# Weight-remainder splits moved from VectorE to GpSimd during the S5 scan, with batched setup powers and a single M1 store

A Trainium2 kernel in raw Bass, reviewed for correctness before it was run.

## The reference

~~~python
import math
import jax, jax.numpy as jnp
from jax import lax
import numpy as np
D_MODEL = 2048
BATCH = 1
SEQ = 1024
DEPTH = 1
CHUNK = 64
EPS = 1e-6
S5_WIDTH = D_MODEL // 2
S5_GROUP = 16
S5_GROUPS = S5_WIDTH // S5_GROUP
S5_STATE = 64
S5_DT_MIN = 1e-3
S5_DT_MAX = 1e-1
RET_HEADS = 8
RET_WIDTH = D_MODEL // 2
RET_V_HEAD = RET_WIDTH // RET_HEADS
RET_QK_HEAD = RET_V_HEAD // 2
RET_QK = RET_HEADS * RET_QK_HEAD
ROPE_BASE = 10000.0
COL_SIZES = (S5_WIDTH, S5_WIDTH, RET_QK, RET_QK, RET_WIDTH, RET_WIDTH, D_MODEL, D_MODEL)
IN_COLS = 2 * S5_WIDTH + 2 * RET_QK + 2 * RET_WIDTH + 2 * D_MODEL
SPLIT_IDX = (S5_WIDTH,
             2 * S5_WIDTH,
             2 * S5_WIDTH + RET_QK,
             2 * S5_WIDTH + 2 * RET_QK,
             2 * S5_WIDTH + 2 * RET_QK + RET_WIDTH,
             2 * S5_WIDTH + 2 * RET_QK + 2 * RET_WIDTH,
             2 * S5_WIDTH + 2 * RET_QK + 2 * RET_WIDTH + D_MODEL)
kernel_name = "hybrid_s5_retention_gated_block"
def rms_norm(x, gain):
    xf = x.astype(jnp.float32)
    y = xf * lax.rsqrt(jnp.mean(xf * xf, axis=-1, keepdims=True) + EPS)
    return (y * gain.astype(jnp.float32)).astype(x.dtype)
def s5_mixer(u, lam_re, lam_im, log_step, b_re, b_im, c_re, c_im, d_skip, w_glu, b_glu):
    bsz, seq, _ = u.shape
    f32 = jnp.float32
    uf = u.astype(f32).reshape(bsz, seq, S5_GROUPS, S5_GROUP)
    lr = lam_re.astype(f32)
    li = lam_im.astype(f32)
    step = jnp.exp(log_step.astype(f32))[:, None]
    mag = jnp.exp(lr * step)
    ang = li * step
    ab_re = mag * jnp.cos(ang)
    ab_im = mag * jnp.sin(ang)
    den = lr * lr + li * li
    nr = ab_re - 1.0
    f_re = (nr * lr + ab_im * li) / den
    f_im = (ab_im * lr - nr * li) / den
    br = b_re.astype(f32)
    bi = b_im.astype(f32)
    bb_re = f_re[..., None] * br - f_im[..., None] * bi
    bb_im = f_re[..., None] * bi + f_im[..., None] * br
    bu_re = jnp.einsum('blgh,gph->blgp', uf, bb_re)
    bu_im = jnp.einsum('blgh,gph->blgp', uf, bb_im)
    a_re = jnp.broadcast_to(ab_re, bu_re.shape)
    a_im = jnp.broadcast_to(ab_im, bu_re.shape)
    def combine(e1, e2):
        a1r, a1i, b1r, b1i = e1
        a2r, a2i, b2r, b2i = e2
        return (a2r * a1r - a2i * a1i,
                a2r * a1i + a2i * a1r,
                a2r * b1r - a2i * b1i + b2r,
                a2r * b1i + a2i * b1r + b2i)
    _, _, xr, xi = lax.associative_scan(combine, (a_re, a_im, bu_re, bu_im), axis=1)
    y = (jnp.einsum('blgp,ghp->blgh', xr, c_re.astype(f32))
         - jnp.einsum('blgp,ghp->blgh', xi, c_im.astype(f32))
         + d_skip.astype(f32).reshape(S5_GROUPS, S5_GROUP) * uf)
    y = y.reshape(bsz, seq, S5_WIDTH)
    g = jax.nn.gelu(y)
    out = g * jax.nn.sigmoid(g @ w_glu.astype(f32) + b_glu.astype(f32))
    return out.astype(u.dtype)
def rotary(t, seq):
    d = t.shape[-1]
    inv = ROPE_BASE ** (-jnp.arange(0, d, 2, dtype=jnp.float32) / d)
    pos = jnp.arange(seq, dtype=jnp.float32)
    angle = pos[:, None] * inv[None, :]
    cos = jnp.cos(angle)[None, :, None, :]
    sin = jnp.sin(angle)[None, :, None, :]
    t1, t2 = t[..., : d // 2], t[..., d // 2:]
    return jnp.concatenate([t1 * cos - t2 * sin, t1 * sin + t2 * cos], axis=-1)
def retention(q, k, v):
    bsz, seq, _ = q.shape
    f32 = jnp.float32
    n = seq // CHUNK
    qh = rotary(q.astype(f32).reshape(bsz, seq, RET_HEADS, RET_QK_HEAD), seq)
    kh = rotary(k.astype(f32).reshape(bsz, seq, RET_HEADS, RET_QK_HEAD), seq) * (RET_QK_HEAD ** -0.5)
    vh = v.astype(f32).reshape(bsz, seq, RET_HEADS, RET_V_HEAD)
    qc = qh.reshape(bsz, n, CHUNK, RET_HEADS, RET_QK_HEAD)
    kc = kh.reshape(bsz, n, CHUNK, RET_HEADS, RET_QK_HEAD)
    vc = vh.reshape(bsz, n, CHUNK, RET_HEADS, RET_V_HEAD)
    log_g = jnp.log1p(-jnp.exp2(-5.0 - jnp.arange(RET_HEADS, dtype=f32)))
    idx = jnp.arange(CHUNK, dtype=f32)
    dmat = jnp.exp(jnp.abs(idx[:, None] - idx[None, :])[None] * log_g[:, None, None])
    scores = jnp.einsum('bnihd,bnjhd->bnhij', qc, kc) * dmat
    inner = jnp.einsum('bnhij,bnjhe->bnihe', scores, vc)
    zeta = jnp.exp((CHUNK - 1.0 - idx)[None, :] * log_g[:, None])
    kv = jnp.einsum('bnjhd,hj,bnjhe->bnhde', kc, zeta, vc)
    chunk_decay = jnp.exp(CHUNK * log_g)[None, :, None, None]
    def step(state, kv_i):
        return state * chunk_decay + kv_i, state
    init = jnp.zeros((bsz, RET_HEADS, RET_QK_HEAD, RET_V_HEAD), f32)
    _, prev = lax.scan(step, init, jnp.moveaxis(kv, 1, 0))
    prev = jnp.moveaxis(prev, 0, 1)
    xi = jnp.exp((idx + 1.0)[None, :] * log_g[:, None])
    cross = jnp.einsum('bnihd,bnhde,hi->bnihe', qc, prev, xi)
    o = (inner + cross).reshape(bsz, seq, RET_HEADS, RET_V_HEAD)
    o = o * lax.rsqrt(jnp.mean(o * o, axis=-1, keepdims=True) + EPS)
    return o.reshape(bsz, seq, RET_WIDTH).astype(q.dtype)
def setup_inputs(seed: int = 0) -> dict:
    key = jax.random.key(seed)
    ks = jax.random.split(key, 20)
    f32 = jnp.float32
    nrm = lambda k, s: jax.random.normal(k, s, f32)
    x = nrm(ks[0], (BATCH, SEQ, D_MODEL))
    norm_pre = 1.0 + 0.01 * nrm(ks[1], (DEPTH, D_MODEL))
    w_in = nrm(ks[2], (DEPTH, D_MODEL, IN_COLS)) * D_MODEL ** -0.5
    lam_re = -0.5 + 0.01 * nrm(ks[3], (DEPTH, S5_GROUPS, S5_STATE))
    lam_im = (math.pi * jnp.arange(S5_STATE, dtype=f32))[None, None, :] + 0.01 * nrm(ks[4], (DEPTH, S5_GROUPS, S5_STATE))
    log_step = jax.random.uniform(ks[5], (DEPTH, S5_GROUPS), f32, math.log(S5_DT_MIN), math.log(S5_DT_MAX))
    s5_b_re = nrm(ks[6], (DEPTH, S5_GROUPS, S5_STATE, S5_GROUP)) * (2 * S5_GROUP) ** -0.5
    s5_b_im = nrm(ks[7], (DEPTH, S5_GROUPS, S5_STATE, S5_GROUP)) * (2 * S5_GROUP) ** -0.5
    s5_c_re = nrm(ks[8], (DEPTH, S5_GROUPS, S5_GROUP, S5_STATE)) * (2 * S5_STATE) ** -0.5
    s5_c_im = nrm(ks[9], (DEPTH, S5_GROUPS, S5_GROUP, S5_STATE)) * (2 * S5_STATE) ** -0.5
    s5_d = nrm(ks[10], (DEPTH, S5_WIDTH))
    w_glu = nrm(ks[11], (DEPTH, S5_WIDTH, S5_WIDTH)) * S5_WIDTH ** -0.5
    b_glu = 0.01 * nrm(ks[12], (DEPTH, S5_WIDTH))
    w_proj_s5 = nrm(ks[13], (DEPTH, S5_WIDTH, D_MODEL)) * S5_WIDTH ** -0.5
    w_proj_ret = nrm(ks[14], (DEPTH, RET_WIDTH, D_MODEL)) * RET_WIDTH ** -0.5
    w_out = nrm(ks[15], (DEPTH, D_MODEL, D_MODEL)) * D_MODEL ** -0.5
    norm_post = 1.0 + 0.01 * nrm(ks[16], (DEPTH, D_MODEL))
    return {"x": x, "norm_pre": norm_pre, "w_in": w_in, "lam_re": lam_re, "lam_im": lam_im,
            "log_step": log_step, "s5_b_re": s5_b_re, "s5_b_im": s5_b_im, "s5_c_re": s5_c_re,
            "s5_c_im": s5_c_im, "s5_d": s5_d, "w_glu": w_glu, "b_glu": b_glu,
            "w_proj_s5": w_proj_s5, "w_proj_ret": w_proj_ret, "w_out": w_out, "norm_post": norm_post}
def reference(x, norm_pre, w_in, lam_re, lam_im, log_step, s5_b_re, s5_b_im, s5_c_re, s5_c_im,
              s5_d, w_glu, b_glu, w_proj_s5, w_proj_ret, w_out, norm_post):
    for l in range(DEPTH):
        h = rms_norm(x, norm_pre[l])
        proj = h @ w_in[l]
        u_s, z_s, q, k, v, z_r, gl_s, gl_r = jnp.split(proj, SPLIT_IDX, axis=-1)
        y_s = s5_mixer(u_s, lam_re[l], lam_im[l], log_step[l], s5_b_re[l], s5_b_im[l],
                       s5_c_re[l], s5_c_im[l], s5_d[l], w_glu[l], b_glu[l]) * jax.nn.silu(z_s)
        y_r = retention(q, k, v) * jax.nn.silu(z_r)
        m = (jax.nn.sigmoid(gl_s) * (y_s @ w_proj_s5[l])
             + jax.nn.sigmoid(gl_r) * (y_r @ w_proj_ret[l]))
        x = x + rms_norm(m @ w_out[l], norm_post[l])
    return x
_drawn_inputs = setup_inputs
def setup_inputs(seed=0):
    import zlib
    import numpy as np
    out = dict(_drawn_inputs(seed))
    spreads = {}
    factors = {'norm_pre': 10.707,
     'lam_re': 64.0,
     'lam_im': 17.397,
     'log_step': 18.164,
     's5_b_re': 34.561,
     's5_b_im': 33.483,
     's5_c_re': 34.828,
     's5_c_im': 35.524,
     'b_glu': 28.37,
     'norm_post': 46.858}
    for name, (base, spread) in spreads.items():
        noise = np.random.default_rng([zlib.crc32(name.encode()), seed]).standard_normal(out[name].shape)
        drawn = base * np.exp(spread * noise) if base else spread * noise
        out[name] = __import__('jax').numpy.asarray(drawn.astype(out[name].dtype))
    for name, factor in factors.items():
        out[name] = (out[name] * factor).astype(out[name].dtype)
    return out
~~~

## The kernel before

This version passed the check below.

Parts that the change does not touch are left out, as marked.

~~~python
import math
from contextlib import ExitStack
import numpy as np
import concourse.bass as bass
from concourse import mybir
F32 = mybir.dt.float32
F32R = mybir.dt.float32r
I32 = mybir.dt.int32
ALU = mybir.AluOpType
ACT = mybir.ActivationFunctionType
AX_X = mybir.AxisListType.X
P = 128
D_MODEL = 2048
SEQ = 1024
CHUNK = 64
EPS = 1e-6
S5_WIDTH = D_MODEL // 2
GROUP = 16
GROUPS = S5_WIDTH // GROUP
STATE = 64
HEADS = 8
V_HEAD = S5_WIDTH // HEADS
QK_HEAD = V_HEAD // 2
ROPE_BASE = 10000.0
PASSES = 2
TOK = SEQ // PASSES
KT_IN = D_MODEL // P
KT_MID = S5_WIDTH // P
COLS = 512
STEP = 8
STEPS = TOK // STEP
BLOCK = 128
BLOCKS = TOK // BLOCK
SLOTS = 4
Q_U, Q_ZS, Q_GLU, Q_Q, Q_K, Q_V, Q_ZR, Q_S, Q_R, Q_OUT = 0, 8, 16, 20, 24, 28, 36, 44, 68, 92
QUADS = 108
Q_MERGE = 6
MERGES = D_MODEL // COLS
B_U, B_ZS, B_GLU, B_QK, B_V, B_ZR, B_S, B_R, B_OUT = 0, 1, 2, 3, 4, 5, 6, 10, 14
BLOCKS_SET = 16
START = 1
CONSTS = 5
SCAN = 5 * STEPS + 2
def build_program(nc, x, xT, wstream, gain_in, gain_out, b_glu, lam_re, lam_im, log_step,
                  b_ri, b_ir, c_ri, c_ir, d_rep, signs, eye, ones, dmat, zeta, xi,
                  gdec, rope, mats, rstd, turned, out):
    with ExitStack() as ctx:
        def sb(name, shape, dt=F32):
            return ctx.enter_context(nc.sbuf_tensor(name, shape, dt))
        def sem(name):
            return ctx.enter_context(nc.semaphore(name))
        raw = sb("raw", [P, SLOTS, COLS])
        w_hi = sb("w_hi", [P, SLOTS, COLS], F32R)
        with nc.sbuf_tensor("plain", [P, SLOTS * COLS + 2 * KT_IN * TOK + 2 * KT_MID * TOK], F32) as plain_mem:
# ... lines 55 to 77 left out
        psum = ctx.enter_context(nc.psum_tensor("psum", [P, 8, COLS], F32))
# ... lines 79 to 81 left out
        PLAIN = {"w_lo": 0, "h_hi": 2048, "h_lo": 2048 + 8192, "y_hi": 2048 + 2 * 8192, "y_lo": 2048 + 2 * 8192 + 4096}
        def plain(name, a, n):
            return plain_mem[:, PLAIN[name] + a:PLAIN[name] + a + n]
        u_chan = area(0, 4096).rearrange("p (j t c) -> p j t c", j=KT_MID, t=STEP)
# ... lines 86 to 198 left out
        rows_free = sem("rows_free")
        pool_waited, pe_waited = sem("pool_waited"), sem("pe_waited")
        block = ctx.enter_context(nc.Block())
        @block.sync
        def _(sp):
            sp.sem_inc(rest_split, SLOTS)
            sp.sem_inc(h_scaled, SLOTS)
            for counted in (m_added, out_squared, out_ready, rows_free, scan_done, state_ready,
                            set_a_emptied, set_b_emptied):
                sp.sem_inc(counted, START)
            sp.sem_inc(squared, SLOTS)
            with sp.Fori(0, PASSES * KT_IN // SLOTS) as i:
                for s in range(SLOTS):
                    sp.wait_ge(squared, i * SLOTS + s + 1)
                    sp.dma_start(raw[:, s, :], xT[i * SLOTS + s]).then_inc(sq_loaded[s], 16)
            sp.wait_ge(squared, PASSES * KT_IN + SLOTS)
            with sp.Fori(0, PASSES) as half:
                def load_unit(q, s):
                    sp.wait_ge(rest_split, (half * QUADS + q) * SLOTS + s + 1)
                    sp.dma_start(raw[:, s, :], wstream[q * SLOTS + s]).then_inc(raw_loaded[s], 16)
                sp.wait_ge(rstd_stored, 16)
                sp.wait_ge(m_added, half * 16 + START)
                sp.dma_start(rstd_in, rstd[half]).then_inc(rstd_loaded, 16)
                with sp.Fori(0, KT_IN // SLOTS) as q:
                    for s in range(SLOTS):
                        load_unit(q, s)
                        sp.wait_ge(h_scaled, half * KT_IN + q * SLOTS + s + 1)
                        sp.dma_start(xt_ring[:, s, :], xT[half * KT_IN + q * SLOTS + s]).then_inc(xt_loaded[s], 16)
                with sp.Fori(KT_IN // SLOTS, QUADS) as q:
                    for s in range(SLOTS):
                        load_unit(q, s)
        window = plain("h_hi", 0, 8192).rearrange("p (g i h) -> p g i h", g=GROUPS, i=STEP)
        m1_stage = area(0, 8192).rearrange("p (g t h) -> p g t h", g=GROUPS, t=STEP)
        m2_stage = area(R2, 8192)
        bb_p = plain("h_lo", 0, 1024).rearrange("p (g h) -> p g h", g=GROUPS)
        bb_q = plain("h_lo", 1024, 1024).rearrange("p (g h) -> p g h", g=GROUPS)
        b_tmp = plain("h_lo", 2048, 1024).rearrange("p (g h) -> p g h", g=GROUPS)
        b_tmp2 = plain("h_lo", 3072, 1024).rearrange("p (g h) -> p g h", g=GROUPS)
        win_tmp = plain("h_lo", 4096, 2048).rearrange("p (g i h) -> p g i h", g=16, i=STEP)
        lags = plain("h_lo", 6144, 1024)
        rstd_stage = plain("h_lo", 7168, 1024)
        cc_p = plain("y_hi", 0, 1024).rearrange("p (g h) -> p g h", g=GROUPS)
        cc_q = plain("y_hi", 1024, 1024).rearrange("p (g h) -> p g h", g=GROUPS)
        m3_stage = [plain("y_hi", 2048 + 1024 * n, 1024).rearrange("p (g t h) -> p g t h", g=8, t=STEP) for n in range(2)]
        m3_tmp = plain("y_lo", 0, 1024).rearrange("p (g t h) -> p g t h", g=8, t=STEP)
        pow_re = plain("y_lo", 1024, 576).rearrange("p (j g) -> p j g", j=9)
        pow_im = plain("y_lo", 1600, 576).rearrange("p (j g) -> p j g", j=9)
        small = tmp[:, :, :].rearrange("p a n -> p (a n)")
        (lam_r, lam_i, step_sb, par_re, par_im, d_sb, s0, s1, s2, s3, s4, s5, s6, s7, s8, s9) = [
            small[:, 64 * n:64 * n + 64] for n in range(16)]
        def copy(eng, dst, src):
            if eng is nc.scalar:
                return eng.activation(dst, src, ACT.Copy)
            return eng.tensor_copy(dst, src)
        def m1_banks(seq, eng, odd):
            done = m1_dve if odd else m1_act
            for n in range(odd, 16, 2):
                seq.wait_ge(m1_full, n + 1)
                gs = slice(32 * (n % 2), 32 * (n % 2) + 32)
                copy(eng, m1_stage[:, gs, n // 2, :], psum[:, n % 8, :].rearrange("p (g h) -> p g h", h=GROUP)).then_inc(done, 1)
        def g_tile(j):
            return tmp[:, j % 2, :].rearrange("p (t c) -> p c t", t=STEP)
        def by_channel(n):
            return turned[n].rearrange("(t q c) -> q t c", t=STEP, q=P)
        def state_inputs(seq, eng, half, odd):
            done = state_in_dve if odd else state_in_act
            for j in range(odd, 8, 2):
                seq.wait_ge(step_in_full, half * 8 + j + 1)
                for par in range(2):
                    for r in range(2):
                        src = psum[64 * r:64 * r + 64, 4 + j % 4, :].rearrange("p (k g c) -> p k g c", k=4, g=2)[:, :, par, :]
                        dst = state[64 * par:64 * par + 64, 1:STEPS + 1, r, 4 * j:4 * j + 4].rearrange("p c k -> p k c")
                        copy(eng, dst, src).then_inc(done, 1)
        def shift_states(seq, eng, half, j, r):
# ... lines 273 to 275 left out
            for par in range(2):
                src = state[64 * par:64 * par + 64, 0:STEPS, r, 4 * j:4 * j + 4].rearrange("p c k -> p k c")
                copy(eng, sc_ring[64 * r:64 * r + 64, j % 2, par::2, :], src).then_inc(done, 1)
        @block.gpsimd
        def _(pool):
# ... lines 281 to 284 left out
            for j in range(8):
                gs = slice(8 * j, 8 * j + 8)
                def powers(a):
                    return a[:, 1:9, gs].rearrange("p t g -> p g t").unsqueeze(3).broadcast_to([P, 8, STEP, GROUP])
                def coefs(a):
                    return a[:, gs, :].unsqueeze(2).broadcast_to([P, 8, STEP, GROUP])
                if j >= 2:
                    pool.wait_ge(m3_stored[j % 2], 16 * (j // 2))
                stage = m3_stage[j % 2]
                pool.tensor_tensor(stage, coefs(cc_p), powers(pow_re), ALU.mult).then_inc(pool_setup, 1)
                if j:
                    pool.wait_ge(pool_setup, 3 * j)
                pool.tensor_tensor(m3_tmp, coefs(cc_q), powers(pow_im), ALU.mult).then_inc(pool_setup, 1)
                pool.wait_ge(pool_setup, 3 * j + 2)
                pool.tensor_tensor(stage, stage, m3_tmp, ALU.subtract).then_inc(pool_setup, 1)
                pool.wait_ge(pool_setup, 3 * j + 3)
                pool.dma_start(mats[2, j], stage.rearrange("p g t h -> p (g t h)")).then_inc(m3_stored[j % 2], 16)
            with pool.Fori(0, PASSES) as half:
                pool.wait_ge(m1_stored, 8 * 16)
                pool.wait_ge(m2_stored, 8 * 16)
                pool.wait_ge(m3_stored[0], 4 * 16)
                pool.wait_ge(m3_stored[1], 4 * 16)
                pool.wait_ge(out_ready, half * 4 + START)
                pool.sem_inc(pool_waited, 1)
                for j in range(4):
                    pool.dma_start(m2_tile(j), mats[1, j]).then_inc(m2_loaded[0], 16)
                def load_mats(j):
                    pool.dma_start(mat_tile(j, 0), mats[0, j]).then_inc(mat_loaded[j], 16)
                    pool.dma_start(mat_tile(j, 1), mats[2, j]).then_inc(mat_loaded[j], 16)
                load_mats(2)
                load_mats(3)
                pool.wait_ge(h_scaled, (half + 1) * KT_IN + SLOTS)
                pool.sem_inc(pool_waited, 1)
                for j in range(4, 8):
                    pool.dma_start(m2_tile(j), mats[1, j]).then_inc(m2_loaded[1], 16)
                for b in range(2):
                    pool.wait_ge(u_stored[b], (half + 1) * 64)
                    pool.sem_inc(pool_waited, 1)
                    for j in range(4 * b, 4 * b + 4):
                        pool.dma_start(u_step[:, 8 * j:8 * j + 8, :],
                                       turned[j].rearrange("(p g c) -> p g c", p=P, g=8)).then_inc(u_loaded[b], 16)
                load_mats(0)
                load_mats(1)
                pool.wait_ge(step_in_full, (half + 1) * 8)
                pool.sem_inc(pool_waited, 1)
                load_mats(4)
                load_mats(5)
                for j in range(2):
                    pool.wait_ge(y_full, half * 8 + j + 1)
                    pool.sem_inc(pool_waited, 1)
                    load_mats(6 + j)
                for j in range(8):
                    pool.wait_ge(g_stored[j], (half + 1) * 16)
                    if j >= 2:
                        pool.wait_ge(g_ready, half * 8 + j - 1)
                    pool.sem_inc(pool_waited, 1)
                    pool.dma_start(tmp[:, j % 2, :].rearrange("p (t c) -> p t c", t=STEP),
                                   by_channel(KT_MID + j)).then_inc(g_loaded[j], 16)
                pool.wait_ge(g_ready, (half + 1) * 8)
                pool.sem_inc(pool_waited, 1)
                pool.dma_start(rope_sb, rope[half]).then_inc(rope_loaded, 16)
                pool.wait_ge(ys_ready, (half + 1) * 2)
                pool.sem_inc(pool_waited, 1)
                pool.dma_start(area(R3 + 2048, 1024), dmat).then_inc(tables_loaded, 16)
                pool.dma_start(zeta_sb, zeta).then_inc(tables_loaded, 16)
                pool.dma_start(xi_sb, xi).then_inc(tables_loaded, 16)
                for t in range(BLOCKS):
                    for par in range(2):
                        n = half * 2 * BLOCKS + 2 * t + par
                        pool.wait_ge(o_inverse, n + 1)
                        pool.sem_inc(pool_waited, 1)
                        pool.tensor_tensor(o_t[t % 2][:, par], o_t[t % 2][:, par], o_sq[:, par], ALU.mult).then_inc(o_scaled, 1)
                        pool.wait_ge(o_scaled, n + 1)
                        pool.sem_inc(pool_waited, 1)
                        dst = z_r[:, par::2, BLOCK * t:BLOCK * t + BLOCK]
                        pool.tensor_tensor(dst, dst, o_t[t % 2][:, par], ALU.mult).then_inc(z_scaled, 1)
                pool.wait_ge(z_scaled, (half + 1) * BLOCKS * 2)
                pool.sem_inc(pool_waited, 1)
                for i in range(2):
                    pool.dma_start(x_rows[:, i, :], x[half * 4 + i]).then_inc(x_loaded, 16)
                pool.wait_ge(yr_ready, (half + 1) * 2)
                pool.sem_inc(pool_waited, 1)
                pool.dma_start(gain_row, gain_out).then_inc(gain_row_loaded, 16)
                pool.wait_ge(m_added, (half + 1) * 16)
                pool.sem_inc(pool_waited, 1)
                for i in range(2):
                    pool.dma_start(x_rows_2[:, i, :], x[half * 4 + 2 + i]).then_inc(x_loaded, 16)
                for i in range(4):
                    pool.wait_ge(out_ready, half * 4 + i + 1 + START)
                    pool.sem_inc(pool_waited, 1)
                    pool.dma_start(out[half * 4 + i], o_row[:, i, :]).then_inc(out_stored, 16)
                pool.wait_ge(out_stored, (half + 1) * 4 * 16)
                pool.sem_inc(rows_free, 1)
            pool.wait_ge(out_stored, PASSES * 4 * 16)
        @block.scalar
        def _(act):
            for dst, src in ((lam_r, lam_re), (lam_i, lam_im), (step_sb, log_step)):
                act.dma_start(dst, src).then_inc(rates_loaded, 16)
            for dst, src in ((sign_sb[:, :], signs), (bb_p, b_ri), (bb_q, b_ir), (cc_p, c_ri), (cc_q, c_ir), (d_sb, d_rep)):
                act.dma_start(dst.rearrange("p g h -> p (g h)") if dst.ndim == 3 else dst, src
                              ).then_inc(params_loaded, 16)
            act.sem_inc(square_added, SLOTS)
            with act.Fori(0, PASSES * KT_IN // SLOTS) as i:
                for s in range(SLOTS):
                    act.wait_ge(sq_loaded[s], i * 16 + 16)
                    act.wait_ge(square_added, i * SLOTS + s + 1)
                    nc.scalar.activation(plain("w_lo", COLS * s, COLS), raw[:, s, :], ACT.Square).then_inc(squared, 1)
            act.wait_ge(consts_loaded, CONSTS * 16)
            act.wait_ge(square_added, PASSES * KT_IN + SLOTS)
            act.wait_ge(eps_ready, 1)
            for p in range(PASSES):
                nc.scalar.activation(rstd_stage[:, TOK * p:TOK * p + TOK], psum[:, 6 + p, :], ACT.Sqrt,
                                     scale=1.0 / D_MODEL, bias=eps_sb[:, 0:1]).then_inc(std_ready, 1)
            for n in range(16):
                act.wait_ge(m2_full, n + 1)
                nc.scalar.activation(m2_stage[:, COLS * n:COLS * n + COLS], psum[:, 2 + n % 4, :],
                                     ACT.Copy).then_inc(m2_copied, 1)
                if n % 2:
                    act.wait_ge(m2_copied, n + 1)
                    act.dma_start(mats[1, n // 2], m2_stage[:, 512 * n - 512:512 * n + 512]).then_inc(m2_stored, 16)
            act.wait_ge(rstd_ready, 1)
            act.dma_start(rstd.rearrange("a p n -> p a n"), rstd_stage.rearrange("p (a n) -> p a n", a=PASSES)
                          ).then_inc(rstd_stored, 16)
            m1_banks(act, nc.scalar, 0)
            act.wait_ge(m1_act, 8)
            act.wait_ge(m1_dve, 8)
            for j in range(8):
                act.dma_start(mats[0, j], area(1024 * j, 1024)).then_inc(m1_stored, 16)
            with act.Fori(0, PASSES) as half:
                def heads(q):
                    for s in range(SLOTS):
                        head(q, s)
                def head(q, s):
                    act.wait_ge(raw_loaded[s], (half * QUADS + q + 1) * 16)
                    act.wait_ge(unit_multiplied, (half * QUADS + q) * SLOTS + s + 1)
                    nc.scalar.activation(w_hi[:, s, :], raw[:, s, :], ACT.Copy).then_inc(head_split, 1)
                def multiplied(q):
                    act.wait_ge(unit_multiplied, (half * QUADS + q) * SLOTS + SLOTS)
                for k in range(KT_IN):
                    act.wait_ge(h_scaled, half * KT_IN + k + 1 + SLOTS)
                    if k == 0:
                        multiplied(0)
                    nc.scalar.activation(h_hi[:, k, :], tmp[:, k % 2, :], ACT.Copy).then_inc(h_head, 1)
                    head(Q_U + k // 4, k % 4)
                def turn_u(b, emptied):
                    for n in range(4):
                        nc.scalar.activation(u_chan[:, 4 * b + n], psum[:, 4 * b + n, :].rearrange("p (c t) -> p t c", t=STEP),
                                             ACT.Copy).then_inc(emptied, 1)
                        act.wait_ge(emptied, (half * BLOCKS_SET + B_U) * 4 + n + 1 + START)
                        act.dma_start(by_channel(4 * b + n), u_chan[:, 4 * b + n]).then_inc(u_stored[b], 16)
                heads(Q_U + 4)
                multiplied(Q_U + 4)
                act.wait_ge(m1_stored, 8 * 16)
                act.wait_ge(m2_stored, 8 * 16)
                act.wait_ge(rows_free, half + START)
                turn_u(0, set_a_emptied)
                for q in range(5, 8):
                    heads(Q_U + q)
                heads(Q_ZS)
                multiplied(Q_ZS)
                turn_u(1, set_b_emptied)
                heads(Q_ZS + 1)
                state_inputs(act, nc.scalar, half, 0)
                for q in range(2, 4):
                    heads(Q_ZS + q)
                heads(Q_ZS + 4)
                multiplied(Q_ZS + 4)
                for n in range(4):
                    nc.scalar.activation(z_s[:, n, :], psum[:, n, :], ACT.Silu).then_inc(set_a_emptied, 1)
                for q in range(5, 8):
                    heads(Q_ZS + q)
                heads(Q_GLU)
                multiplied(Q_GLU)
                for n in range(4):
                    nc.scalar.activation(z_s[:, 4 + n, :], psum[:, 4 + n, :], ACT.Silu).then_inc(set_b_emptied, 1)
# ... lines 460 to 478 left out
                for j in range(4, 8):
                    g_heads(j)
                heads(Q_GLU + 1)
                heads(Q_GLU + 2)
                multiplied(Q_GLU + 2)
                for n in range(4):
                    nc.scalar.activation(gate[:, n, :], psum[:, n, :], ACT.Sigmoid,
# ... lines 486 to 595 left out
        def _(dve):
            V = nc.vector
            steps = [0]
            def then(ins):
                steps[0] += 1
                ins.then_inc(setup_step, 1)
                dve.wait_ge(setup_step, steps[0])
            def ts(dst, src, a, op, b=None, op2=ALU.bypass):
                if b is None:
# ... lines 605 to 609 left out
            MAGIC = 12582912.0
# ... lines 611 to 632 left out
            dve.wait_ge(rates_loaded, 3 * 16)
            exp(s0, step_sb, s1, s2, s3)
            tt(s4, lam_r, s0, ALU.mult)
            exp(par_re, s4, s1, s2, s3)
            tt(s4, lam_i, s0, ALU.mult)
            ts(s1, s4, 2.0 / math.pi, ALU.mult)
            rint(s1, s1)
            half_pi = [1.5703125, 4.8351287841796875e-4, -3.1385570764541626e-7, 6.077100506506192e-11]
            then(V.scalar_tensor_tensor(s2, s1, -half_pi[0], s4, ALU.mult, ALU.add))
            for c in half_pi[1:]:
                then(V.scalar_tensor_tensor(s2, s1, -c, s2, ALU.mult, ALU.add))
            ts(s3, s1, 0.25, ALU.mult, -0.375, ALU.add)
            rint(s3, s3)
            then(V.scalar_tensor_tensor(s1, s3, -4.0, s1, ALU.mult, ALU.add))
            tt(s5, s2, s2, ALU.mult)
            poly(s6, s5, [2.7557319e-6, -1.98412698e-4, 8.33333333e-3, -1.66666667e-1, 1.0])
            tt(s6, s6, s2, ALU.mult)
            poly(s7, s5, [2.48015873e-5, -1.38888889e-3, 4.16666667e-2, -0.5, 1.0])
            ts(s3, s1, 1.0, ALU.is_equal)
            ts(s4, s1, 3.0, ALU.is_equal)
            tt(s3, s3, s4, ALU.add)
            ts(s4, s3, -1.0, ALU.mult, 1.0, ALU.add)
            tt(s8, s6, s4, ALU.mult)
            tt(s9, s7, s3, ALU.mult)
            tt(s8, s8, s9, ALU.add)
            tt(s7, s7, s4, ALU.mult)
            tt(s6, s6, s3, ALU.mult)
            tt(s7, s7, s6, ALU.add)
            ts(s3, s1, 2.0, ALU.is_ge, -2.0, ALU.mult)
            ts(s3, s3, 1.0, ALU.add)
            tt(s8, s8, s3, ALU.mult)
            ts(s3, s1, 1.0, ALU.is_equal)
            ts(s4, s1, 2.0, ALU.is_equal)
            tt(s3, s3, s4, ALU.add)
            ts(s3, s3, -2.0, ALU.mult, 1.0, ALU.add)
            tt(s7, s7, s3, ALU.mult)
            then(V.memset(pow_re[:, 0, :], 1.0))
            then(V.memset(pow_im[:, 0, :], 0.0))
            tt(pow_im[:, 1, :], par_re, s8, ALU.mult)
            tt(pow_re[:, 1, :], par_re, s7, ALU.mult)
            for j in range(2, 9):
                a, b = j // 2, j - j // 2
                tt(s1, pow_re[:, a, :], pow_re[:, b, :], ALU.mult)
                tt(s2, pow_im[:, a, :], pow_im[:, b, :], ALU.mult)
                tt(pow_re[:, j, :], s1, s2, ALU.subtract)
                tt(s1, pow_re[:, a, :], pow_im[:, b, :], ALU.mult)
                tt(s2, pow_im[:, a, :], pow_re[:, b, :], ALU.mult)
                tt(pow_im[:, j, :], s1, s2, ALU.add)
            dve.wait_ge(params_loaded, 6 * 16)
            V.tensor_scalar(cc_p, cc_p, sign_sb[:, 0:1], None, ALU.mult).then_inc(powers_ready, 1)
            tt(s1, lam_r, lam_r, ALU.mult)
            tt(s2, lam_i, lam_i, ALU.mult)
            tt(s1, s1, s2, ALU.add)
            then(V.reciprocal(s1, s1))
            ts(s0, pow_re[:, 1, :], -1.0, ALU.add)
            tt(s2, s0, lam_r, ALU.mult)
            tt(s3, pow_im[:, 1, :], lam_i, ALU.mult)
            tt(s2, s2, s3, ALU.add)
            tt(par_re, s2, s1, ALU.mult)
            tt(s2, pow_im[:, 1, :], lam_r, ALU.mult)
            tt(s3, s0, lam_i, ALU.mult)
            tt(s2, s2, s3, ALU.subtract)
            tt(par_im, s2, s1, ALU.mult)
            def by_group(a):
                return a.unsqueeze(2).broadcast_to([P, GROUPS, GROUP])
            then(V.tensor_scalar(bb_q, bb_q, sign_sb[:, 1:2], None, ALU.mult))
            tt(b_tmp, bb_p, by_group(par_im), ALU.mult)
# ... lines 700 to 702 left out
            tt(bb_q, bb_q, by_group(par_re), ALU.mult)
            tt(bb_q, bb_q, b_tmp, ALU.subtract)
            for par in range(2):
                half_rows = slice(64 * par, 64 * par + 64)
                for r in range(2):
                    then(V.tensor_copy(scan_re[half_rows, r, :], pow_re[half_rows, 8, par::2]))
                    ts(scan_im[half_rows, r, :], pow_im[half_rows, 8, par::2], 1.0 if r else -1.0, ALU.mult)
            for part in range(4):
                gs = slice(16 * part, 16 * part + 16)
                def powers(a):
                    return a[:, 0:8, gs][:, ::-1, :].rearrange("p i g -> p g i").unsqueeze(3).broadcast_to([P, 16, STEP, GROUP])
                def coefs(a):
                    return a[:, gs, :].unsqueeze(2).broadcast_to([P, 16, STEP, GROUP])
                tt(window[:, gs], coefs(bb_p), powers(pow_re), ALU.mult)
                tt(win_tmp, coefs(bb_q), powers(pow_im), ALU.mult)
                V.tensor_tensor(window[:, gs], window[:, gs], win_tmp, ALU.add).then_inc(window_ready, 1)
                dve.wait_ge(window_ready, part + 1)
# ... lines 720 to 722 left out
            lags_3d = lags.rearrange("p (g h) -> p g h", h=GROUP)
            tt(lags_3d, ident[:, P - GROUP:P].unsqueeze(1).broadcast_to([P, GROUPS, GROUP]),
               d_sb.unsqueeze(2).broadcast_to([P, GROUPS, GROUP]), ALU.mult)
            dve.wait_ge(lags_full, 1)
            V.tensor_tensor(lags, lags, psum[:, 0:2, :].rearrange("p b n -> p (b n)"), ALU.add).then_inc(lags_ready, 1)
            m1_banks(dve, V, 1)
            with dve.Fori(0, PASSES) as half:
                def rests(q):
                    for s in range(SLOTS):
                        rest(q, s)
                def rest(q, s):
                    dve.wait_ge(head_split, (half * QUADS + q) * SLOTS + s + 1)
                    V.tensor_tensor(w_lo[:, s, :], raw[:, s, :], w_hi[:, s, :].bitcast(F32),
                                    ALU.subtract).then_inc(rest_split, 1)
                def multiplied(q):
                    dve.wait_ge(unit_multiplied, (half * QUADS + q) * SLOTS + SLOTS)
                def scan_step(c):
                    now = half * SCAN + c * 5 + 1 + START
                    dve.wait_ge(scan_done, now)
# ... lines 742 to 755 left out
                    V.scalar_tensor_tensor(tmp[:, k % 2, :], xt_ring[:, k % 4, :], gain_sb[:, k:k + 1],
                                           rstd_in, ALU.mult, ALU.mult).then_inc(h_scaled, 1)
                scale_h(0)
                for k in range(KT_IN):
                    if k + 1 < KT_IN:
                        scale_h(k + 1)
                    dve.wait_ge(h_head, half * KT_IN + k + 1)
                    V.tensor_tensor(h_lo[:, k, :], tmp[:, k % 2, :], h_hi[:, k, :].bitcast(F32),
                                    ALU.subtract).then_inc(h_ready, 1)
                    rest(Q_U + k // 4, k % 4)
                for q in range(4, 8):
                    rests(Q_U + q)
                rests(Q_ZS)
                rests(Q_ZS + 1)
                state_inputs(dve, V, half, 1)
                dve.wait_ge(state_in_act, (half + 1) * 16)
                dve.wait_ge(state_in_dve, (half + 1) * 16)
                V.tensor_copy(state[:, 0], carry[:, :, :]).then_inc(scan_done, 1)
                for c in range(STEPS - 7 * 2 * SLOTS):
                    scan_step(c)
                with dve.Fori(0, 7) as i:
                    for s in range(SLOTS):
                        rest(Q_ZS + 2 + i, s)
                        for c in range(2):
                            scan_step(i * 8 + (STEPS - 7 * 2 * SLOTS + 2 * s + c))
                dve.wait_ge(scan_done, half * SCAN + 5 * STEPS + 1 + START)
                V.tensor_copy(carry[:, :, :], state[:, STEPS]).then_inc(scan_done, 1)
                shift_states(dve, V, half, 0, 0)
                shift_states(dve, V, half, 1, 0)
                for j in range(8):
                    if j + 2 < 8:
                        shift_states(dve, V, half, j + 2, 0)
                for j in range(8):
                    dve.wait_ge(g_head, half * 8 + j + 1)
                    dve.wait_ge(y_full, half * 8 + (5 + j // 4))
                    V.tensor_tensor(y_lo[:, j, :].rearrange("p (c t) -> p c t", t=STEP), g_tile(j),
                                    y_hi[:, j, :].rearrange("p (c t) -> p c t", t=STEP).bitcast(F32),
                                    ALU.subtract).then_inc(g_ready, 1)
                rests(Q_GLU + 1)
                def glu(b):
                    emptied = set_b_emptied if b else set_a_emptied
                    base = half * 24 + 12 * b
                    for n in range(4):
# ... lines 799 to 807 left out
                        V.tensor_tensor(z_s[:, k, :], z_s[:, k, :], tmp[:, 0, :], ALU.mult).then_inc(glu_step, 1)
                rests(Q_GLU + 2)
                glu(0)
                rests(Q_GLU + 3)
                rests(Q_Q)
                multiplied(Q_Q)
                glu(1)
                rests(Q_Q + 1)
                for n in range(2):
                    dve.wait_ge(ys_head, half * 2 + n + 1)
                    V.tensor_tensor(y_lo[:, 4 * n:4 * n + 4, :], z_s[:, 4 * n:4 * n + 4, :],
                                    y_hi[:, 4 * n:4 * n + 4, :].bitcast(F32), ALU.subtract).then_inc(ys_ready, 1)
                for q in range(2, 4):
                    rests(Q_Q + q)
                def rotate(dst, b, emptied, first, j):
                    dve.wait_ge(rope_loaded, (half + 1) * 16)
                    base = half * 32 + 16 * b + 8 * j
# ... lines 825 to 834 left out
                    for hh in range(4):
                        pair, par = (4 * j + hh) // 2, hh % 2
                        rows = slice(32 * hh, 32 * hh + 32)
                        V.tensor_tensor(dst[64 * par:64 * par + 32, pair, :], gate[rows, 0, :], gate[rows, 1, :],
                                        ALU.subtract).then_inc(rope_done, 1)
                        V.tensor_tensor(dst[64 * par + 32:64 * par + 64, pair, :], gate[rows, 2, :], gate[rows, 3, :],
                                        ALU.add).then_inc(rope_done, 1)
# ... lines 842 to 906 left out
                for n in range(2):
                    dve.wait_ge(yr_head, half * 2 + n + 1)
                    V.tensor_tensor(y_lo[:, 4 * n:4 * n + 4, :], z_r[:, 4 * n:4 * n + 4, :],
                                    y_hi[:, 4 * n:4 * n + 4, :].bitcast(F32), ALU.subtract).then_inc(yr_ready, 1)
                def m_rests(n):
                    dve.wait_ge(m_head, half * 4 + n + 1)
                    V.tensor_tensor(h_lo[:, 4 * n:4 * n + 4, :], m_t[:, 4 * n:4 * n + 4, :],
                                    h_hi[:, 4 * n:4 * n + 4, :].bitcast(F32), ALU.subtract).then_inc(m_ready, 1)
                def merge_sums(b):
                    multiplied(Q_R + b * Q_MERGE + 6)
# ... lines 917 to 966 left out
        def _(pe):
            T = nc.tensor
# ... lines 969 to 1002 left out
            with pe.Fori(0, PASSES) as half:
                def unit_ready(q, s):
                    pe.wait_ge(rest_split, (half * QUADS + q) * SLOTS + s + 1 + SLOTS)
                def columns_out(q, first, x_hi, x_lo, tiles, ready=None):
                    for k in range(tiles):
                        if ready is not None:
# ... lines 1009 to 1017 left out
                        last.then_inc(unit_multiplied, 1)
                def rows_out(q, first, x_hi, x_lo, pick, ready=None, tiles=KT_IN):
                    for k in range(tiles):
                        if ready is not None:
# ... lines 1022 to 1034 left out
                empty(set_a_emptied, 0)
                columns_out(Q_U, 0, h_hi, h_lo, KT_IN, lambda k: pe.wait_ge(h_ready, half * KT_IN + k + 1))
                empty(set_b_emptied, 0)
                columns_out(Q_U + 4, 4, h_hi, h_lo, KT_IN)
# ... lines 1039 to 1067 left out
                empty(set_a_emptied, B_ZS + 1)
                columns_out(Q_GLU, 0, y_hi, y_lo, KT_MID, lambda k: pe.wait_ge(g_ready, half * 8 + k + 1))
                pe.wait_ge(gelu_done, (half + 1) * 8)
                columns_out(Q_GLU + 2, 4, y_hi, y_lo, KT_MID)
# ... lines 1072 to 1142 left out
                pe.wait_ge(ys_ready, (half + 1) * 2)
                pe.sem_inc(pe_waited, 1)
                with pe.Fori(0, MERGES) as b:
                    q0 = Q_S + b * Q_MERGE
# ... lines 1147 to 1149 left out
                    empty(set_a_emptied, B_S + 1 + b)
                    pe.sem_inc(pe_waited, 1)
                with pe.Fori(0, MERGES) as b:
                    q0 = Q_R + b * Q_MERGE
# ... lines 1154 to 1157 left out
                    empty(set_a_emptied, B_R + 1 + b)
                    pe.sem_inc(pe_waited, 1)
                for c in range(4):
                    which, first = (set_a_emptied, 0) if c % 2 == 0 else (set_b_emptied, 4)
# ... lines 1162 to 1191 left out
def rope_table():
# ... lines 1193 to 1196 left out
    both = np.tile(both, (P // half, 1, 1)).reshape(P, 2, PASSES, TOK).transpose(2, 0, 1, 3)
    return np.ascontiguousarray(both, dtype=np.float32)
def layouts(x, norm_pre, w_in, lam_re, lam_im, log_step, s5_b_re, s5_b_im, s5_c_re, s5_c_im,
# ... lines 1200 to 1223 left out
    d = np.tile(s5_d[0].reshape(GROUPS, GROUP).T, (STEP, 1))
# ... lines 1225 to 1246 left out
def kernel(**inputs):
# ... lines 1248 to 1251 left out
    args = {n: nc.dram_tensor(f"in_{n}", a.shape, F32, kind="ExternalInput").ap() for n, a in arrays.items()}
    args["mats"] = nc.dram_tensor("mats", (3, 8, P, 1024), F32, kind="Internal").ap()
    args["rstd"] = nc.dram_tensor("rstd", (PASSES, P, TOK), F32, kind="Internal").ap()
    args["turned"] = nc.dram_tensor("turned", (2 * KT_MID, P * TOK), F32, kind="Internal").ap()
    args["out"] = nc.dram_tensor("out_rows", (SEQ // P, P, D_MODEL), F32, kind="ExternalOutput").ap()
# ... lines 1257 to 1260 left out
~~~

## The change

The change shortens VectorE's critical path. GpSimd computes the low parts of the weight units for quads `Q_ZS + 2` through `Q_GLU` while VectorE runs the 64-step scan without interruption in a compact loop. The setup powers of the S5 transition are formed by doubling, in batches of 1, 2 and 4, so far fewer dependent instructions are waited for. The eight stores of the M1 matrices become one larger DMA, and its waits fall to 16.

~~~diff
--- before.py
+++ after.py
@@ -242,8 +242,9 @@
         m3_stage = [plain("y_hi", 2048 + 1024 * n, 1024).rearrange("p (g t h) -> p g t h", g=8, t=STEP) for n in range(2)]
         m3_tmp = plain("y_lo", 0, 1024).rearrange("p (g t h) -> p g t h", g=8, t=STEP)
         pow_re = plain("y_lo", 1024, 576).rearrange("p (j g) -> p j g", j=9)
         pow_im = plain("y_lo", 1600, 576).rearrange("p (j g) -> p j g", j=9)
+        powers_tmp = plain("h_lo", 4096, 1024).rearrange("p (n g) -> p n g", n=16)
         small = tmp[:, :, :].rearrange("p a n -> p (a n)")
         (lam_r, lam_i, step_sb, par_re, par_im, d_sb, s0, s1, s2, s3, s4, s5, s6, s7, s8, s9) = [
             small[:, 64 * n:64 * n + 64] for n in range(16)]
         def copy(eng, dst, src):
@@ -299,9 +300,9 @@
                 pool.tensor_tensor(stage, stage, m3_tmp, ALU.subtract).then_inc(pool_setup, 1)
                 pool.wait_ge(pool_setup, 3 * j + 3)
                 pool.dma_start(mats[2, j], stage.rearrange("p g t h -> p (g t h)")).then_inc(m3_stored[j % 2], 16)
             with pool.Fori(0, PASSES) as half:
-                pool.wait_ge(m1_stored, 8 * 16)
+                pool.wait_ge(m1_stored, 16)
                 pool.wait_ge(m2_stored, 8 * 16)
                 pool.wait_ge(m3_stored[0], 4 * 16)
                 pool.wait_ge(m3_stored[1], 4 * 16)
                 pool.wait_ge(out_ready, half * 4 + START)
@@ -328,8 +329,14 @@
                 pool.wait_ge(step_in_full, (half + 1) * 8)
                 pool.sem_inc(pool_waited, 1)
                 load_mats(4)
                 load_mats(5)
+                with pool.Fori(Q_ZS + 2, Q_GLU + 1) as q:
+                    for s in range(SLOTS):
+                        pool.wait_ge(head_split, (half * QUADS + q) * SLOTS + s + 1)
+                        pool.sem_inc(pool_waited, 1)
+                        pool.tensor_tensor(w_lo[:, s, :], raw[:, s, :], w_hi[:, s, :].bitcast(F32),
+                                           ALU.subtract).then_inc(rest_split, 1)
                 for j in range(2):
                     pool.wait_ge(y_full, half * 8 + j + 1)
                     pool.sem_inc(pool_waited, 1)
                     load_mats(6 + j)
@@ -407,10 +414,10 @@
                           ).then_inc(rstd_stored, 16)
             m1_banks(act, nc.scalar, 0)
             act.wait_ge(m1_act, 8)
             act.wait_ge(m1_dve, 8)
-            for j in range(8):
-                act.dma_start(mats[0, j], area(1024 * j, 1024)).then_inc(m1_stored, 16)
+            act.dma_start(mats[0].rearrange("j p n -> p j n"), area(0, 8192).rearrange("p (j n) -> p j n", j=8)
+                          ).then_inc(m1_stored, 16)
             with act.Fori(0, PASSES) as half:
                 def heads(q):
                     for s in range(SLOTS):
                         head(q, s)
@@ -433,9 +440,9 @@
                         act.wait_ge(emptied, (half * BLOCKS_SET + B_U) * 4 + n + 1 + START)
                         act.dma_start(by_channel(4 * b + n), u_chan[:, 4 * b + n]).then_inc(u_stored[b], 16)
                 heads(Q_U + 4)
                 multiplied(Q_U + 4)
-                act.wait_ge(m1_stored, 8 * 16)
+                act.wait_ge(m1_stored, 16)
                 act.wait_ge(m2_stored, 8 * 16)
                 act.wait_ge(rows_free, half + START)
                 turn_u(0, set_a_emptied)
                 for q in range(5, 8):
@@ -669,16 +676,23 @@
             then(V.memset(pow_re[:, 0, :], 1.0))
             then(V.memset(pow_im[:, 0, :], 0.0))
             tt(pow_im[:, 1, :], par_re, s8, ALU.mult)
             tt(pow_re[:, 1, :], par_re, s7, ALU.mult)
-            for j in range(2, 9):
-                a, b = j // 2, j - j // 2
-                tt(s1, pow_re[:, a, :], pow_re[:, b, :], ALU.mult)
-                tt(s2, pow_im[:, a, :], pow_im[:, b, :], ALU.mult)
-                tt(pow_re[:, j, :], s1, s2, ALU.subtract)
-                tt(s1, pow_re[:, a, :], pow_im[:, b, :], ALU.mult)
-                tt(s2, pow_im[:, a, :], pow_re[:, b, :], ALU.mult)
-                tt(pow_im[:, j, :], s1, s2, ALU.add)
+            def bunch(a, first, count):
+                return a[:, first:first + count, :]
+            for m in (1, 2, 4):
+                re_m = pow_re[:, m:m + 1, :].broadcast_to([P, m, GROUPS])
+                im_m = pow_im[:, m:m + 1, :].broadcast_to([P, m, GROUPS])
+                p_rr, p_ii, p_ri, p_ir = [powers_tmp[:, 4 * n:4 * n + m, :] for n in range(4)]
+                V.tensor_tensor(p_rr, bunch(pow_re, 1, m), re_m, ALU.mult).then_inc(setup_step, 1)
+                V.tensor_tensor(p_ii, bunch(pow_im, 1, m), im_m, ALU.mult).then_inc(setup_step, 1)
+                V.tensor_tensor(p_ri, bunch(pow_re, 1, m), im_m, ALU.mult).then_inc(setup_step, 1)
+                V.tensor_tensor(p_ir, bunch(pow_im, 1, m), re_m, ALU.mult).then_inc(setup_step, 1)
+                steps[0] += 4
+                dve.wait_ge(setup_step, steps[0])
+                V.tensor_tensor(bunch(pow_re, m + 1, m), p_rr, p_ii, ALU.subtract).then_inc(setup_step, 1)
+                steps[0] += 1
+                tt(bunch(pow_im, m + 1, m), p_ri, p_ir, ALU.add)
             dve.wait_ge(params_loaded, 6 * 16)
             V.tensor_scalar(cc_p, cc_p, sign_sb[:, 0:1], None, ALU.mult).then_inc(powers_ready, 1)
             tt(s1, lam_r, lam_r, ALU.mult)
             tt(s2, lam_i, lam_i, ALU.mult)
@@ -770,15 +784,11 @@
                 state_inputs(dve, V, half, 1)
                 dve.wait_ge(state_in_act, (half + 1) * 16)
                 dve.wait_ge(state_in_dve, (half + 1) * 16)
                 V.tensor_copy(state[:, 0], carry[:, :, :]).then_inc(scan_done, 1)
-                for c in range(STEPS - 7 * 2 * SLOTS):
-                    scan_step(c)
-                with dve.Fori(0, 7) as i:
-                    for s in range(SLOTS):
-                        rest(Q_ZS + 2 + i, s)
-                        for c in range(2):
-                            scan_step(i * 8 + (STEPS - 7 * 2 * SLOTS + 2 * s + c))
+                with dve.Fori(0, STEPS // 4) as i:
+                    for c in range(4):
+                        scan_step(i * 4 + c)
                 dve.wait_ge(scan_done, half * SCAN + 5 * STEPS + 1 + START)
                 V.tensor_copy(carry[:, :, :], state[:, STEPS]).then_inc(scan_done, 1)
                 shift_states(dve, V, half, 0, 0)
                 shift_states(dve, V, half, 1, 0)
~~~

## The check

The check is the build for the chip, then a run in the instruction-level simulator with its race detector on. The run must end, and the outputs must be finite and agree with the reference within bounds. The ways it can end:

A. it passes
B. a data race: two accesses to the same memory (SBUF, PSUM or DRAM) that nothing orders, a PSUM bank conflict among them
C. a semaphore race: a wait that different increments can meet, or an increment or clear that is not ordered with a wait and can change what the wait sees
D. deadlock or hang: instructions wait on each other for ever, whether the build finds the cycle, the simulator stops, or the run times out
E. NaN or inf turns up in an output or on the way
F. wrong values: finite, but they differ from the reference by more than the check allows
G. a read of memory that was never written or still holds another tile's data, or an access out of bounds
H. the build refuses the kernel: no space, an operand or instruction that the hardware rules do not allow, or a check of the builder such as low-precision accumulation
I. the chip stops the program with an error

## The review, before the run

**Powers.** For m = 1, 2, 4 the batch writes powers 2, then 3–4, then 5–8, which fits the nine rows.
- The products are `rr - ii` and `ri + ir`, which is correct.
- Four increments are matched by `steps[0] += 4` and a wait. The `pow_re` increment is added by hand, and the following `tt` waits for both writes.
- `powers_tmp` shares bytes with `win_tmp`. VectorE uses that only later, after the powers have been waited for. Safe.

**M1 store.** `mats[0].rearrange("j p n -> p j n")` against `area(0, 8192)` viewed as `p j n` gives the same bytes per `j` as before.
- One DMA gives 16, and both visible waits become 16.
- ScalarE waits for `m1_act` and `m1_dve` before issuing. Safe.

**Scan.** `STEPS // 4` is 16 trips of 4, so steps 0–63 each run once. The `scan_done` thresholds stay linear in the step number.

**Coverage of the splits.** `pool.Fori(Q_ZS + 2, Q_GLU + 1)` covers quads 10–16, the seven removed from VectorE. VectorE resumes at `rests(Q_GLU + 1)`, quad 17. No unit is skipped or doubled.

**Deadlock.** GpSimd enters its loop after `step_in_full` reaches 8. ScalarE also needs the step inputs before `heads(Q_ZS + 2)`. Heads through quad 16 need products only through quad 15, which precede the y phase. The later `y_full` waits therefore close no cycle.

**Data slots.** `head_split` orders ScalarE's `w_hi` write before GpSimd reads it. That head waits for `unit_multiplied`, so the old `w_lo` slot is free. The operands are SBUF only. The output dtype on GpSimd is new, a small build risk.

**PSUM.** The splits of quads 10 and up used to follow VectorE's waits on `state_in_act` and `state_in_dve`. They now follow `step_in_full` and `head_split` instead. If TensorE has no explicit wait on `state_in_dve` before refilling banks 4–7, VectorE's last read of bank 7 has lost its order. Those lines are not shown.

**Least trusted place: `rest_split` now has two compute producers.** Its waits are counts, one for each unit, so here all its increments must be totally ordered.

*VectorE to GpSimd.* Pool(10,0) follows all eight step inputs. Inputs 5 and 7 should need VectorE to have emptied banks 5 and 7, which follows its quad-9 splits in its FIFO. This handoff is plausibly ordered.

*GpSimd to VectorE.* Take half 0, counting SP's initial 4.
- After Pool(16,0) the semaphore is 69.
- TensorE's wait for (16,1) is 16·4+1+1+4 = 70. SP's reload of slot 1 for quad 17 also waits for 17·4+1+1 = 70.
- VectorE's (17,0) needs `head_split` for (17,0). That needs only product (16,0), so only Pool(16,0).
- Nothing on this path requires Pool(16,1), (16,2) or (16,3) to have completed. VectorE's (17,0) increment could raise 69 to 70 in place of Pool(16,1).
- TensorE would then read an unfinished `w_lo[:, 1]`, and SP could overwrite `raw[:, 1]` while GpSimd reads it.

The only other link is GpSimd program order: its loop, then the `g_loaded` DMAs, `g_head`, and VectorE's `g_ready` loop. GpSimd never waits for its own quad-16 splits before issuing those DMAs. The Trainium skill's PSUM page says a sequencer waits for earlier engine instructions to be dispatched, not completed. The kernel honours this elsewhere, with `pool.wait_ge(z_scaled, ...)` before a DMA. In simulated time the splits finish long before, so values should be right. A detector based on ordering can still object. A wait by VectorE on `rest_split` for all of quad 16 before `rests(Q_GLU + 1)` would close this.

**Numerics.** The powers are regrouped, and the split arithmetic is unchanged.

Chances: A 0.36, B 0.10, C 0.42, D 0.03, E 0.01, F 0.03, G 0.01, H 0.03, I 0.01.

Forecast: C

## The result

The version failed with a semaphore race.

~~~text
SemaphoreRace: DVE (I-4242) increments semaphore 105:rest_split from 72 to 73 and is not ordered after SP (I-11713)'s wait for it >= 70, which can be met by Pool (I-413) (incremented it to 70) and also by this update: on hardware the wait may pass after either.
~~~

## The repair

A later version passed the same check. Against the failing version:

~~~diff
--- before.py
+++ after.py
@@ -795,18 +795,19 @@
                 for j in range(8):
                     if j + 2 < 8:
                         shift_states(dve, V, half, j + 2, 0)
                 for j in range(8):
                     dve.wait_ge(g_head, half * 8 + j + 1)
                     dve.wait_ge(y_full, half * 8 + (5 + j // 4))
                     V.tensor_tensor(y_lo[:, j, :].rearrange("p (c t) -> p c t", t=STEP), g_tile(j),
                                     y_hi[:, j, :].rearrange("p (c t) -> p c t", t=STEP).bitcast(F32),
                                     ALU.subtract).then_inc(g_ready, 1)
+                dve.wait_ge(rest_split, (half * QUADS + Q_GLU + 1) * SLOTS + SLOTS)
                 rests(Q_GLU + 1)
                 def glu(b):
                     emptied = set_b_emptied if b else set_a_emptied
                     base = half * 24 + 12 * b
                     for n in range(4):
                         k = 4 * b + n
                         dve.wait_ge(emptied, (half * BLOCKS_SET + B_GLU) * 4 + n + 1 + START)
                         if n or b:
                             dve.wait_ge(glu_step, base + 3 * n)
~~~

## Why

The change gave `rest_split` a second compute producer. GpSimd now increments it for quads `Q_ZS + 2` (10) to `Q_GLU` (16), and VectorE takes over again at `rests(Q_GLU + 1)` (17). The waits on this semaphore are totals, so a wait vouches for a particular unit only if no later unit's increment can arrive before that unit's own.

**Counting the message, first pass (`half` = 0).** SP starts the semaphore with `sp.sem_inc(rest_split, SLOTS)`, which is 4. After unit (q, s) it stands at 4 + 4q + s + 1.
- Unit (16,1) takes it to 70. This is the tool's "Pool (I-413) (incremented it to 70)".
- Unit (16,3) takes it to 72, the last of GpSimd's splits.
- Unit (17,0) takes it to 73. This is the tool's DVE increment "from 72 to 73".
- SP's `sp.wait_ge(rest_split, (half * QUADS + q) * SLOTS + s + 1)` asks for 70 at q = 17, s = 1. That wait guards the reload of `raw[:, 1]`, which GpSimd's split (16,1) reads.

**Why nothing orders them.** VectorE's split (17,0) waits for `head_split`. That head waits for its own raw load and for `unit_multiplied`, both of which concern slot 0. Neither requires GpSimd's split (16,1) to have finished.

There is a longer path. GpSimd's splits come before its `g_loaded` DMAs, which lead to `g_head` and to VectorE's loop before `rests(Q_GLU + 1)`. For the quad-16 splits the link on GpSimd is only program order, since no wait in the code shown requires them to finish before the DMAs are issued. The checker did not count that as completion.

With (16,1) still in flight the count could be 69. VectorE's increment would then make it 70 and release SP's wait early. The run saw the benign order, but the other is permitted.

TensorE waits for the same total at (16,1): 4·16 + 1 + 1 + 4 = 70. By the code it was exposed to the same substitution; the message names only SP.

**The repair.** Its one line is `dve.wait_ge(rest_split, (half * QUADS + Q_GLU + 1) * SLOTS + SLOTS)`, placed before `rests(Q_GLU + 1)`.
- In the first pass it waits for 72, and in the second for (108 + 17)·4 + 4 = 504.
- VectorE has not yet added its own quad-17 units, so 72 can be reached only when all GpSimd splits through (16,3) have counted.
- VectorE's next increment therefore follows every GpSimd increment of that pass. A wait for 70 can then be met only by GpSimd's.

This is a cure, because a real completion order is added; no wait value was loosened. It need not order SP's wait itself before VectorE's increment: once 70 has been reached by the right producer, a later increment does no harm.

**What has nothing to do with it.** The doubled powers, the single M1 store with its waits of 16, and the 16 × 4 scan loop are not in the repair's diff, and the repaired version passed. The handoff in the other direction, from VectorE's quad 9 to GpSimd's quad 10, got no new wait either and passed.

**Not settled.** Several lines of the step-input and y phases are left out above, so which of them order the quad-9 handoff cannot be quoted. The message reports one pair; it does not say how many others were unordered.

## On a chip

Were VectorE's increment to come first on a chip, SP's DMA could overwrite `raw[:, 1]`, or TensorE could read `w_lo[:, 1]`, while GpSimd is still working on that slot, giving silently wrong weights; nothing shown here says that a chip allows it. The Trainium skill's PSUM page does not settle it: of a sequencer instruction such as a nop it says that the sequencer waits for earlier instructions to be dispatched, not completed, but the link here is a GpSimd DMA. By the code's order a long chain of DMAs and y-phase work lies between, so it may seldom or never show; no chip run is shown.

## The review in hindsight

The review was right, down to the totals. The deciding step was to test the handoff back to VectorE separately and to ask what (17,0) really requires: "Nothing on this path requires Pool(16,1), (16,2) or (16,3) to have completed." It named SP's reload of slot 1 for quad 17 as waiting for 70, which is the wait in the message.

It also found the longer link, GpSimd's program order into the `g_loaded` DMAs, and gave the reason it does not count. The wait it proposed, on all of quad 16 before `rests(Q_GLU + 1)`, is the repair.

The PSUM suspicion about `state_in_dve` got 0.10 for B. The repaired version passed without touching it, so the check found no missing order there. The 0.36 left on passing fits the review's hedge that a detector based on ordering "can still object"; the message shows that this one does.

## What to carry to other kernels

When part of a counted semaphore's increments moves to another engine and its waits ask for the count unit by unit, check both handoffs: the new producer's first increment must follow the old one's last, and the old producer's first increment on return must follow the new one's last. Work out the totals at the border and ask whether another engine's increment could stand in for an unfinished one. An engine's program order into its later DMAs is not completion of its earlier compute. Here a wait by the returning producer for the exact total of the other's work closed the gap; check that no other increment can make up such a total.
